# A change to a kernel

A Trainium2 kernel in raw Bass. Each change is traced through the code before it is run; then its result is given, and at the end why.

## The inputs

From the reference program:

~~~python
D_MODEL = 1024
BATCH = 1
SEQ = 1024
DEPTH = 1
N_FOX_HEADS = 8
FOX_HEAD_DIM = 64
FOX_WIDTH = N_FOX_HEADS * FOX_HEAD_DIM
N_DIFF_HEADS = 4
DIFF_QK_DIM = 64
DIFF_V_DIM = 2 * DIFF_QK_DIM
DIFF_QK_WIDTH = N_DIFF_HEADS * 2 * DIFF_QK_DIM
DIFF_WIDTH = N_DIFF_HEADS * DIFF_V_DIM
MIX_WIDTH = FOX_WIDTH + DIFF_WIDTH
IN_SIZES = (FOX_WIDTH, FOX_WIDTH, FOX_WIDTH, N_FOX_HEADS,
            DIFF_QK_WIDTH, DIFF_QK_WIDTH, DIFF_WIDTH)
IN_WIDTH = sum(IN_SIZES)
IN_SPLITS = tuple(int(v) for v in np.cumsum(IN_SIZES)[:-1])
ROPE_THETA = 500000.0
ROPE_DIM = DIFF_QK_DIM // 4
D_FF = 2816
FFN_RESIDUAL_WEIGHT = 0.5
Q_BLOCK = 128
RMS_EPS = 1e-6
DEPTH_2 = 2
CHUNK = 64
N_META = 16
EPS = 1e-6
N_EVEN = (DEPTH_2 + 1) // 2
N_ODD = DEPTH_2 // 2
CONV_W = 4
LRU_WIDTH = D_MODEL
LRU_BLOCKS = 4
LRU_BLOCK = LRU_WIDTH // LRU_BLOCKS
RG_LRU_C = 8.0
SSD_WIDTH = D_MODEL
SSD_HEAD_DIM = 64
SSD_HEADS = SSD_WIDTH // SSD_HEAD_DIM
SSD_GROUPS = 2
SSD_HPG = SSD_HEADS // SSD_GROUPS
def setup_inputs(seed=0):
    out = dict(first_inputs(seed))
    for name, value in second_inputs(seed + 1).items():
        if name != "x":
            out[name + "_2"] = value
    return out
def setup_inputs(seed=0):
    import zlib
    import numpy as np
    out = dict(_drawn_inputs(seed))
    spreads = {}
    factors = {'ffn1_post_g': 3.858,
     'mix_post_g': 3.456,
     'fox_forget_b': 8.0,
     'diff_lambda_q1': 8.0,
     'diff_subln_g': 4.391,
     'ffn2_pre_g': 5.502,
     'ffn2_post_g': 7.944,
     'lru_b_a_2': 8.0,
     'lru_b_x_2': 5.633,
     'ssd_d_2': 4.597,
     'ssd_norm_2': 2.852,
     'odd_norm_2': 3.24}
    for name, (base, spread) in spreads.items():
        noise = np.random.default_rng([zlib.crc32(name.encode()), seed]).standard_normal(out[name].shape)
        drawn = base * np.exp(spread * noise) if base else spread * noise
        out[name] = __import__('jax').numpy.asarray(drawn.astype(out[name].dtype))
    for name, factor in factors.items():
        out[name] = (out[name] * factor).astype(out[name].dtype)
    return out
~~~

## The kernel

This version passes the check below. Parts that the changes do not touch are left out, as marked.

~~~python
import itertools
import math
import concourse.bass as bass
from concourse import mybir
import numpy as np
D = 1024
T1 = 1024
META = 16
T2 = T1 + META
TK = 9 * 128
EPS = 1e-6
NEG = -1e30
HALVES = [(0, 512), (512, 1024)]
CHUNKS = [(0, 352), (352, 704), (704, 1040)]
# ... lines 15 to 56 left out
UNIT_AT = {name: n for n, name in enumerate(UNITS)}
# ... lines 58 to 62 left out
for _name, _w in [("ffn1_pre_g", 8), ("ffn1_post_g", 8), ("mix_pre_g", 8), ("mix_post_g", 8),
                  ("ffn2_pre_g", 8), ("ffn2_post_g", 8), ("even_norm_2", 8), ("odd_norm_2", 8),
                  ("final_norm_2", 8), ("lru_conv_w_2", 32), ("lru_conv_b_2", 8), ("lru_b_a_2", 8),
# ... lines 66 to 71 left out
MATS = ["ident", "ones", "rot"]
MATS2 = ["triu", "low", "ntri", "nones"]
class Sig:
    def __init__(self, handle, planned):
        self.h, self.planned, self.n, self.vals = handle, planned, 0, {}
    def up(self, key, by=1):
        self.n += by
        assert key not in self.vals
        self.vals[key] = self.n
        return self.h, by
    def val(self, key):
        return 1 if self.planned is None else self.planned[key]
class Sigs:
# ... lines 85 to 92 left out
    def up(self, name, key, by=1):
        return self[name].up(key, by)
# ... lines 95 to 102 left out
class Eng:
    def __init__(self, x, S, K):
        self.x, self.S, self.K = x, S, K
        self.seen, self.banks, self.held = {}, {}, {}
        self.nlate = self.nw = 0
    def wait_ge(self, name, key):
        sig = self.S[name]
        v = sig.val(key)
        if self.seen.get(name, 0) < v:
            self.seen[name] = v
            self.x.wait_ge(sig.h, v)
    def bank(self, b):
        for name, key in self.banks.get(b, ()):
            self.wait_ge(name, key)
class Buffers:
    def __init__(self, nc, ctx):
        self.nc = nc
        base = 16512
        at = self.at
# ... lines 122 to 142 left out
        f0 = o
        self.fxh, self.fxl = at("fxh", [8, T1], F32R, x0), at("fxl", [8, T1], F32R, x0 + 32768)
        self.rs1 = [at("rs1a", [256], F32, x0 + 65536), at("rs1b", [256], F32, f0 + 73728)]
        self.lam, self.lams = at("mlam", [256], F32, x0 + 65536), at("lams", [8], F32, f0 + 74752)
        self.acc = at("acc", [8, T1], F32, f0)
        self.hh, self.hl = at("hh", [4, T1], F32R, f0 + 32768), at("hl", [4, T1], F32R, f0 + 49152)
        self.t = [at(f"t{n}", [512], F32, f0 + off + 2048 * i)
                  for n, (off, i) in enumerate((off, i) for off in (65536, 57344, 40960) for i in range(4))]
        q0 = f0 + 32768
        self.ot = at("ot", [8, T1], F32, f0)
# ... lines 153 to 171 left out
        self.uh, self.ul = at("uh", [2, T2], F32R, f0), at("ul", [2, T2], F32R, f0 + 8320)
        self.yh, self.yl = at("yh", [2, T2], F32R, f0 + 16640), at("yl", [2, T2], F32R, f0 + 24960)
        self.lxin = [at("lxin0", [T2 + 8], F32, f0 + 33280), at("lxin1", [T2 + 8], F32, f0 + 70720)]
        self.lu = [at(f"lu{i}", [T2], F32, f0 + 37472 + 4160 * i) for i in range(2)]
        self.lb = [at(f"lb{i}", [T2], F32, f0 + 45792 + 4160 * i) for i in range(4)]
        self.lsm = at("lsm", [64], F32, f0 + 62432)
        self.lz = [at(f"lz{i}", [352], F32, f0 + 62688 + 1408 * i) for i in range(2)]
        self.lg = at("lg", [T2], F32, f0 + 66560)
        self.ldec, self.ltmp = at("ldec", [16], F32, f0 + 74784), at("ltmp", [64], F32, f0 + 47104)
# ... lines 181 to 188 stand in the diff
        self.sdt = at("sdt", [9, 16], F32, f0 + 62720)
        self.sxin = [at("sxin0", [T2 + 8], F32, f0 + 63296), at("sxin1", [T2 + 8], F32, r0)]
        self.scv = [at("scv0", [T2], F32, f0 + 67488), at("scv1", [T2], F32, r0 + 4192)]
        self.sz = [at(f"sz{i}", [352], F32, r0 + 8352 + 1408 * i) for i in range(2)]
        self.szin = [at(f"szin{i}", [T2], F32, f0 + 4160 * i) for i in range(8)]
        p = x0
# ... lines 195 to 216 left out
        many = iter(range(f0 + 33280, f0 + 33280 + 29 * 1408, 1408))
# ... lines 218 to 223 left out
        self.oot = at("oot", [8, T2], F32, f0)
        p = f0 + 33280
# ... lines 226 to 248 left out
    def at(self, name, shape, dt, off):
        return self.nc.alloc_sbuf_tensor_at(name, [128] + shape, dt, offset=off)
    def v(self, name, i=0):
        c = VEC[name] + i
        return self.vec[:, c:c + 1]
    def m(self, name):
        if name in MATS2:
            i = MATS2.index(name)
            return self.mat2[:, i * 128:(i + 1) * 128]
        i = MATS.index(name)
        return self.mat[:, i * 128:(i + 1) * 128]
    def bank(self, b, n=512, p0=0, p1=128):
        return self.ps[p0:p1, b * 512:b * 512 + n]
# ... lines 262 to 270 left out
    S, K = sp.S, sp.K
# ... lines 272 to 279 left out
    S, K = act.S, act.K
# ... lines 281 to 287 left out
def pool_units(pool, i):
    S, K = pool.S, pool.K
    while pool.nw <= min(i, NUNITS - 1):
        n = pool.nw
        pool.wait_ge("w_hi", n)
        pool.x.tensor_tensor(K.wlo[n % 3][:, :], K.raw[n % 2][:, :], K.whi[n % 3][:, :],
                             ALU.subtract).then_inc(*S.up("w_lo", n))
        pool.nw += 1
# ... lines 296 to 304 left out
def pe_product(pe, out, K, part, key, wait=None):
    S = pe.S
    for k in range(K):
# ... lines 308 to 313 left out
        if k == K - 1:
            last.then_inc(*S.up("pe_group", key))
# ... lines 316 to 320 left out
def dve_rsqrt(dve, K, tag, st, p, n, dim, factor):
    S = dve.S
    R, V = K.t[2 + 2 * p][:, 0:n], K.t[5][:, 0:n]
# ... lines 324 to 334 left out
class Late:
    def __init__(self, tag, c, pre, banks, dest, post=None, factor=1.0, ready=None, gates=(), xfree=(), back=None,
                 destfree=(), second=False):
# ... lines 338 to 340 left out
        self.second = second
        if second:
            c0, c1 = self.cols = CHUNKS[c]
# ... lines 344 to 362 left out
def even_tiles(K, c):
    return [(K.lr[c], 0, CHUNKS[c][1] - CHUNKS[c][0])]
def even_norms():
    return [Late("n4", c, "even_norm_2", (c, (5, 7, 0)[c]), even_tiles, "ffn2_post_g", 0.5,
                 lambda k, c=c: ("dve_acc", (2, 10, k, min(c, 1))), [("pe_group", ("d", 2, 9, 7, 1))],
                 [("pe_group", ("u", 2, 21, 1))],
                 destfree=[("pool_ffn", (2, 21, 1)), ("dve_ffn", ("us", 2, 21, 1))], second=True) for c in range(3)]
def norm_tiles(K, L, st):
    c0, c1 = L.cols if st else L.acols
    V, R = (K.lv[L.c], K.ly[L.c]) if L.second else (K.t[5 + 2 * L.c], K.t[4 + 2 * L.c])
    return V[:, 0:c1 - c0], R[:, 0:c1 - c0]
def rows_of(K, L, k):
    c0, c1 = L.cols
    return K.res[:, k, c0:c1] if L.second else K.res[:, k, META + c0:META + c1]
def high_of(K, L, k):
    c0, c1 = L.cols
    return (K.xh if L.second else K.fxh)[:, k, c0:c1]
# ... lines 380 to 385 stand in the diff
    else:
        e.wait_ge("late_y", (L.tag, k))
def act_square(act, L, st, k):
    S, K = act.S, act.K
    q = act.nlate
    act.nlate += 1
    if st:
        rows_ready(act, L, k)
        src = rows_of(K, L, k)
    else:
        act.wait_ge(*L.ready(k))
        src = K.acc[:, k, L.acols[0]:L.acols[1]]
    n = L.cols[1] - L.cols[0] if st else L.acols[1] - L.acols[0]
    if k == 0:
        for g in L.gates:
# ... lines 401 to 407 stand in the diff
    pe.nlate += 1
    b = L.banks[st]
    n = L.cols[1] - L.cols[0] if st else L.acols[1] - L.acols[0]
# ... lines 411 to 417 stand in the diff
        pe.banks[b] = [("late_root", (L.tag, st, "v"))]
def dve_variance(dve, L, st):
    S, K = dve.S, dve.K
    V, R = norm_tiles(K, L, st)
    dve.wait_ge("pe_late", (L.tag, st))
    if st and L.post is not None:
# ... lines 424 to 426 left out
def act_root(act, L, st):
    S, K = act.S, act.K
    V, R = norm_tiles(K, L, st)
# ... lines 430 to 435 left out
def dve_root(dve, L, st):
    S, K = dve.S, dve.K
    V, R = norm_tiles(K, L, st)
# ... lines 439 to 450 left out
    for i, (tile, o, n) in enumerate(pieces):
        key = (L.tag, 1, "r") if i == len(pieces) - 1 else (L.tag, 1, "r", i)
        dve.x.scalar_tensor_tensor(tile[:, 0:n], V[:, o:o + n], 1.5, R[:, o:o + n], ALU.add,
                                   ALU.mult).then_inc(*S.up("late_root", key))
def dve_apply(dve, L, k):
    S, K = dve.S, dve.K
    c0, c1 = L.acols
# ... lines 458 to 466 left out
    S, K = act.S, act.K
# ... lines 468 to 473 left out
    S, K = dve.S, dve.K
# ... lines 475 to 484 left out
    for L in norms:
# ... lines 486 to 489 left out
def pe_ffn(pe, f, norms, after):
    S, K = pe.S, pe.K
# ... lines 492 to 494 left out
        for c, (c0, c1) in enumerate(HALVES):
# ... lines 496 to 505 left out
        S.freed[ig] = "pe_group", ("g", f, j, 1)
        S.freed[iu] = "pe_group", ("u", f, j, 1)
    def down_group(b, c, ft, wh, wl):
        nonlocal nb
        c0, c1 = HALVES[c]
        pb = 4 + nb % 4
        nb += 1
        def part(k):
            o = k * 512 + ft % 4 * 128
            s = (2 * b + k) % 4
            return wh[:, o:o + 128], wl[:, o:o + 128], K.hh[:, s, c0:c1], K.hl[:, s, c0:c1]
# ... lines 517 to 521 left out
    def down(b):
        for h in range(2):
            i, wh, wl = pe_unit(pe, f"D{f}.{b}.{h}")
            for fi in range(4):
                for c in range(2):
                    down_group(b, c, 4 * h + fi, wh, wl)
# ... lines 528 to 544 left out
def ffn_places(e, f, gate_up, down_group, units, after):
# ... lines 546 to 550 left out
    for b in range(11):
        at_gate_up(2 * b)
        if b:
            for h in range(2):
                units(e, UNIT_AT[f"D{f}.{b - 1}.{h}"] + 1)
                for fi in range(4):
                    for c in range(2):
                        down_group(b - 1, c, 4 * h + fi)
# ... lines 559 to 568 left out
def act_ffn(act, f, norms, after):
    S, K = act.S, act.K
    def gate_up(j, c):
        c0, c1 = HALVES[c]
# ... lines 573 to 581 left out
        act.x.activation(K.hh[:, s, c0:c1], eb, ACT.Copy).then_inc(*S.up("act_ffn", ("hh", f, j, c)))
    ffn_places(act, f, gate_up, lambda b, c, ft: None, act_units, after)
def dve_ffn(dve, f, norms, after):
    S, K = dve.S, dve.K
    nb = 0
    def scaled(out, b, c, what, j):
        pieces = side_tiles(K, c)
        for i, (tile, o, n) in enumerate(pieces):
            key = (what, f, j, c) if i == len(pieces) - 1 else (what, f, j, c, i)
            dve.x.tensor_tensor(out[:, o:o + n], K.bank(b)[:, o:o + n], tile[:, 0:n],
                                ALU.mult).then_inc(*S.up("dve_ffn", key))
# ... lines 593 to 609 left out
        c0, c1 = HALVES[c]
# ... lines 611 to 614 left out
            dve.x.tensor_copy(acc, pp).then_inc(*S.up("dve_acc", (f, b, ft, c)))
        else:
            dve.x.tensor_tensor(acc, acc, pp, ALU.add).then_inc(*S.up("dve_acc", (f, b, ft, c)))
    ffn_places(dve, f, gate_up, down_group, lambda e, i: None, after)
def pool_ffn(pool, f, norms, after):
    S, K = pool.S, pool.K
    def gate_up(j, c):
        c0, c1 = HALVES[c]
        s = j % 4
        pool.wait_ge("act_ffn", ("hh", f, j, c))
        if j == 2 and c == 0:
            late_done(pool, norms)
        pool.x.tensor_tensor(K.hl[:, s, c0:c1], K.t[2 * c + 1][:, :], K.hh[:, s, c0:c1],
                             ALU.subtract).then_inc(*S.up("pool_ffn", (f, j, c)))
    ffn_places(pool, f, gate_up, lambda b, c, ft: None, pool_units, after)
def act_in(act, norms):
    S, K = act.S, act.K
    act_units(act, UNIT_AT["U1.0"])
    act.wait_ge("dve_lru", "e1")
    act.x.activation(K.ltmp[:, 8:16], K.ltmp[:, 8:16], ACT.Exp).then_inc(*S.up("act_lru", "e1"))
    for L in norms:
# ... lines 636 to 644 left out
    for L in norms:
# ... lines 646 to 727 left out
class IntoMixerPool:
# ... lines 729 to 734 left out
    def end(self):
        pool_units(self.pool, UNIT_AT["IN.24"] + 2)
# ... lines 737 to 785 left out
class IntoEvenDve:
# ... lines 787 to 795 left out
    def end(self):
# ... lines 797 to 819 left out
        K = dve.K
        dve.wait_ge("dve_lru", "n8")
        dve.x.tensor_copy(K.lsm[:, 32:48], K.ldec[:, :]).then_inc(*dve.S.up("dve_lru", "decay"))
        dve_first(dve, 0)
        for k in range(8):
            dve_apply(dve, d, k)
            if k:
# ... lines 827 to 836 stand in the diff
    def __init__(self, pool, norms):
        self.pool, self.norms = pool, norms
    def begin(self):
        pass
    def beside(self, ft):
        pass
    def end(self):
        pool, K = self.pool, self.pool.K
        pool_units(pool, UNIT_AT["E.8"])
        pool.wait_ge("pe_group", ("d", 2, 10, 7, 1))
        pool.wait_ge("dve_ffn", ("mul", 2, 21, 1))
        for ti in range(2):
            pool.x.memset(K.lxin[ti][:, 0:3], 0.0).then_inc(*pool.S.up("pool_lru", ("zero", ti)))
# ... lines 850 to 1028 left out
def pe_mixer(pe, norms, after):
    S, K = pe.S, pe.K
    PS = K.ps
    def gate(c):
        c0, c1 = HALVES[c]
# ... lines 1034 to 1038 left out
        S.freed[i] = "pe_group", ("gate", c)
    def project(t):
        for w, (which, u) in enumerate(MIX_PROJ):
# ... lines 1042 to 1059 left out
        c0, c1 = HALVES[0]
# ... lines 1061 to 1152 left out
            last = pe.x.matmul(PS[64 * i:64 * i + 64, 2560:3072], K.m("ones")[:, 0:64], sum_tile(K, t, c)[:, i, :])
# ... lines 1154 to 1170 left out
        c0, c1 = HALVES[c]
# ... lines 1172 to 1178 left out
    def var(t, c, r):
        pe.bank(2 * r)
        pe.wait_ge("act_mix", ("square", t, c))
        pe.x.matmul(K.bank(2 * r), K.m("ones"), K.mb[:, 0, :]).then_inc(*S.up("pe_mix", ("var", t, c)))
# ... lines 1183 to 1218 left out
    c0, c1 = HALVES[1]
# ... lines 1220 to 1226 left out
        S.freed[i] = "pe_group", ("out", f, 1)
        pe_out_step(pe, after, f)
    pe_out_end(pe, after)
def act_mixer(act, norms, after):
    S, K = act.S, act.K
    PS = K.ps
    late_done(act, norms)
    def project(t):
        for w, (which, u) in enumerate(MIX_PROJ):
# ... lines 1236 to 1295 left out
    def square(t, c):
        c0, c1 = HALVES[c]
        act.wait_ge("dve_mix", ("sum", t, c))
        act.x.activation(K.mb[:, 0, :], K.ot[:, t, c0:c1], ACT.Square).then_inc(*S.up("act_mix", ("square", t, c)))
    def var(t, c, r):
        R, V = K.mb[:, 0, :], K.mb[:, 1, :]
# ... lines 1302 to 1306 left out
        (c0, c1), (k0, k1) = HALVES[c], PARTS[p]
# ... lines 1308 to 1355 left out
def dve_mixer(dve, norms, after):
    S, K = dve.S, dve.K
    PS = K.ps
# ... lines 1359 to 1364 left out
    dve.x.tensor_scalar(K.mones[:, :], K.m("ones"), -1.0, None, ALU.mult).then_inc(*S.up("dve_mix", "ones"))
    for c, (c0, c1) in enumerate(HALVES):
# ... lines 1367 to 1374 left out
        for w, (which, u) in enumerate(MIX_PROJ):
# ... lines 1376 to 1396 left out
        c0, c1 = HALVES[0]
# ... lines 1398 to 1414 left out
        c0, c1 = HALVES[c]
# ... lines 1416 to 1422 left out
        c0, c1 = HALVES[c]
# ... lines 1424 to 1433 left out
        c0, c1 = HALVES[c]
# ... lines 1435 to 1446 left out
    def root(t, c):
        c0, c1 = HALVES[c]
        o = K.ot[:, t, c0:c1]
        R, V = K.mb[:, 0, :], K.mb[:, 1, :]
# ... lines 1451 to 1496 left out
    c0, c1 = HALVES[1]
# ... lines 1498 to 1502 left out
def pool_mixer(pool, A, norms):
    S, K = pool.S, pool.K
    pool.wait_ge("ld_meta", 0)
    for c, (c0, c1) in enumerate(((0, META + 512), (META + 512, T2))):
# ... lines 1507 to 1509 left out
    def project(t):
        for w, (which, u) in enumerate(MIX_PROJ):
            pool_units(pool, UNIT_AT[mixer_unit(t, u)] + 1)
            for c in range(2):
# ... lines 1514 to 1517 left out
                if c:
                    pool_units(pool, UNIT_AT[mixer_unit(t, u)] + 2)
                yield
    def rows():
        for f in range(8):
            pool_units(pool, UNIT_AT[f"OUT.{f}"] + 1)
# ... lines 1524 to 1547 left out
        c0, c1 = HALVES[c]
# ... lines 1549 to 1557 left out
        (c0, c1), (k0, k1) = HALVES[c], PARTS[p]
# ... lines 1559 to 1590 left out
    for f in range(8):
        pool_units(pool, UNIT_AT[f"OUT.{f}'"] + 1)
    pool_units(pool, UNIT_AT["OUT.7'"] + 2)
def even_places(e, first, conv_in, conv, out_rows, gate, recur, z_unit, finish=lambda g, tj: None):
    for g in range(4):
        if g:
            for ti in range(2):
                if (g, ti) != (1, 1):
                    conv_in(g, ti)
                conv(g, ti)
            gate(g, 0)
            for hh in range(2):
                out_rows(g - 1, hh)
# ... lines 1604 to 1610 left out
        finish(g, 1)
    z_unit(0)
    z_unit(1)
    for hh in range(2):
        out_rows(3, hh)
FIRST = ("E.0", "E.1", "E.8")
FIRST_BANK = {"E.0": (0, 1, 2), "E.1": (3, 4, 3), "E.8": (6, 5, 7)}
# ... lines 1618 to 1628 stand in the diff
    for c, (c0, c1) in enumerate(CHUNKS):
        b = banks[c]
        pe.bank(b)
        pe_product(pe, K.bank(b, c1 - c0), 8, eight(K, wh, wl, c0, c1), (name, c))
        pe.banks[b] = [freed(c)]
    S.freed[i] = "pe_group", (name, 2)
def gate_free(g, tj):
    if tj:
        return [("dve_conv", (2 * g, 3))]
    return [("dve_lru", ("gate", g - 1, 0))] if g else []
def pe_even(pe, norms):
    S, K = pe.S, pe.K
    def first():
        freed = {"E.0": lambda c: ("dve_lru", ("xin", 0, c)), "E.1": lambda c: ("dve_lru", ("xin", 1, c)),
                 "E.8": lambda c: ("dve_lru", ("silu", 0, 0, c))}
        for c, (c0, c1) in enumerate(CHUNKS):
            for name in FIRST:
                i, wh, wl = pe_unit(pe, name)
                b = FIRST_BANK[name][c]
# ... lines 1648 to 1658 left out
    def conv_in(g, ti):
        tile = 2 * g + ti
        pe_unit3(pe, f"E.{tile}", conv_banks(ti), lambda c: ("dve_lru", ("xin", tile, c)))
    def gate(g, tj):
        pe_unit3(pe, f"E.{8 + 2 * g + tj}", gate_banks(g, tj), lambda c: ("dve_lru", ("silu", g, tj, c)))
    def recur(g, tj):
# ... lines 1665 to 1669 left out
        for which in range(2):
            for c, (c0, c1) in enumerate(CHUNKS):
# ... lines 1672 to 1676 left out
                pe_product(pe, K.bank(b, c1 - c0), 2, part, ("L", g, tj, which, c))
                pe.banks[b] = [("act_lru", ("sig", g, tj, which, c))]
        if tj:
            S.freed[i] = "pe_group", ("L", g, 1, 1, 2)
    def out_rows(g, hh):
        i, wh, wl = pe_unit(pe, f"EO.{g}.{hh}")
        for tj in range(2):
# ... lines 1684 to 1690 stand in the diff
                pe.bank(b)
                pe_product(pe, K.bank(b, c1 - c0), 2, part, ("EO", g, 4 * hh + fi, c))
                pe.banks[b] = [("dve_rows", (g, 4 * hh + fi, c))]
        S.freed[i] = "pe_group", ("EO", g, 4 * hh + 3, 2)
    def z_unit(k):
        pe_unit3(pe, f"E.{16 + k}", conv_banks(k), lambda c: ("dve_z", (k, c)))
    even_places(pe, first, conv_in, lambda g, ti: None, out_rows, gate, recur, z_unit)
def act_even(act, norms):
    S, K = act.S, act.K
# ... lines 1700 to 1702 left out
    def sigmoid(g, tj, c):
        c0, c1 = CHUNKS[c]
        act.wait_ge("dve_lru", ("gs", g, tj, c))
        act.x.activation(K.bank(gate_banks(g, tj)[c], c1 - c0), gate_tile(K, tj)[:, c0:c1],
                         ACT.Sigmoid).then_inc(*S.up("act_lru", ("sg", g, tj, c)))
    def first():
# ... lines 1709 to 1712 left out
        conv(0, 0)
        act_units(act, UNIT_AT["L.0"])
        conv(0, 1)
# ... lines 1716 to 1720 left out
    def conv(g, ti):
        tile = 2 * g + ti
        act.wait_ge("dve_conv", (tile, 3))
        if g:
            act.wait_ge("pe_group", ("L", g - 1, 1, 1, 2))
        act.x.activation(K.uh[:, ti, :], K.lu[ti][:, :], ACT.Copy).then_inc(*S.up("act_lru", ("uh", g, ti)))
# ... lines 1727 to 1732 left out
    def recur(g, tj):
        tile = 2 * g + tj
        act_units(act, UNIT_AT[f"L.{g}"] + 1)
        for which, dst, bname in ((0, R_, "lru_b_a_2"), (1, I_, "lru_b_x_2")):
            if (g, tj) != (0, 0):
                pg, pt = (g, 0) if tj else (g - 1, 1)
                act.wait_ge("dve_lru", ("ir" if which == 0 else "scan", pg, pt))
            for c, (c0, c1) in enumerate(CHUNKS):
# ... lines 1741 to 1745 left out
        act.wait_ge("dve_lru", "decay")
# ... lines 1747 to 1753 left out
        act.wait_ge("dve_lru", ("clip", g, tj))
# ... lines 1755 to 1758 left out
        act.wait_ge("dve_lru", ("half", g, tj))
        act.x.activation(R_, R_, ACT.Exp, scale=0.5).then_inc(*S.up("act_lru", ("mult", g, tj)))
    def finish(g, tj):
        act.wait_ge("dve_lru", ("gate", g, tj))
# ... lines 1763 to 1765 left out
    def out_rows(g, hh):
        act_units(act, UNIT_AT[f"EO.{g}.{hh}"] + 1)
        act_units(act, UNIT_AT[f"EO.{g}.{hh}"] + 2)
    def z_unit(k):
        nonlocal nz
        act_units(act, UNIT_AT[f"E.{16 + k}"] + 1)
        for c, (c0, c1) in enumerate(CHUNKS):
            z = K.lzs[nz % 2][:, 0:c1 - c0]
            act.wait_ge("dve_z", (k, c))
            act.x.activation(z, z, ACT.Silu).then_inc(*S.up("act_z", (k, c)))
            nz += 1
        act_units(act, UNIT_AT[f"E.{16 + k}"] + 2)
# ... lines 1778 to 1783 stand in the diff
                        ALU.add).then_inc(*S.up("dve_conv", (key, 0)))
    for k in range(1, 4):
        dve.wait_ge("dve_conv", (key, k - 1))
        dve.x.scalar_tensor_tensor(out, x[:, k:k + T2], K.v(wname, nw * k + tile), out, ALU.mult,
                                   ALU.add).then_inc(*S.up("dve_conv", (key, k)))
class Decay:
    def __init__(self, dve):
        self.dve, self.S, self.n = dve, dve.S, 0
        K = dve.K
        self.L, self.E1, self.Z, self.Z2 = [K.ltmp[:, 8 * i:8 * i + 8] for i in range(4)]
        self.AC, self.N8 = K.ldec[:, 0:8], K.ldec[:, 8:16]
        self.lam = K.vec[:, VEC["lru_lambda_2"]:VEC["lru_lambda_2"] + 8]
    def step(self, i):
        self.n += 1
        i.then_inc(*self.S.up("dve_lru", ("decay", self.n)))
        self.dve.wait_ge("dve_lru", ("decay", self.n))
    def begin(self):
        dve, step, S, L, E1, Z, Z2, AC = self.dve, self.step, self.S, self.L, self.E1, self.Z, self.Z2, self.AC
        step(dve.x.tensor_scalar(L, self.lam, -1.0, None, ALU.mult))
        dve.x.tensor_tensor(E1, L, self.lam, ALU.min).then_inc(*S.up("dve_lru", "e1"))
# ... lines 1804 to 1809 left out
    def end(self):
        dve, step, S, L, Z, Z2, AC = self.dve, self.step, self.S, self.L, self.Z, self.Z2, self.AC
# ... lines 1812 to 1817 left out
        dve.x.tensor_scalar(self.N8, AC, -1.0, None, ALU.mult).then_inc(*S.up("dve_lru", "n8"))
def dve_xin(dve, g, ti, c, b):
    S, K = dve.S, dve.K
    tile = 2 * g + ti
    c0, c1 = CHUNKS[c]
    dve.wait_ge("pe_group", (f"E.{tile}", c))
    if g:
        dve.wait_ge("dve_conv", (tile - 2, 3))
        if ti == 0:
            dve.wait_ge("dve_lru", ("gate", g - 1, 1))
    dve.x.tensor_tensor(K.lxin[ti][:, 3 + c0:3 + c1], K.bank(b, c1 - c0), K.lr[c][:, 0:c1 - c0],
                        ALU.mult).then_inc(*S.up("dve_lru", ("xin", tile, c)))
def dve_gate(dve, g, tj, c):
    S, K = dve.S, dve.K
    c0, c1 = CHUNKS[c]
# ... lines 1833 to 1835 left out
    dve.x.tensor_tensor(gate_tile(K, tj)[:, c0:c1], K.bank(gate_banks(g, tj)[c], c1 - c0), K.lr[c][:, 0:c1 - c0],
                        ALU.mult).then_inc(*S.up("dve_lru", ("gs", g, tj, c)))
# ... lines 1838 to 1841 left out
def dve_first(dve, c):
    dve_first_root(dve, c)
    for ti in range(2):
        dve_xin(dve, 0, ti, c, FIRST_BANK[f"E.{ti}"][c])
    dve_gate(dve, 0, 0, c)
def dve_even(dve, norms):
    S, K = dve.S, dve.K
    R_, I_, A_, L_ = (t[:, :] for t in K.lb)
    nz = 0
    def silu(g, tj, c):
        G = gate_tile(K, tj)
        c0, c1 = CHUNKS[c]
        dve.wait_ge("act_lru", ("sg", g, tj, c))
        dve.x.tensor_tensor(G[:, c0:c1], K.bank(gate_banks(g, tj)[c], c1 - c0), G[:, c0:c1],
                            ALU.mult).then_inc(*S.up("dve_lru", ("silu", g, tj, c)))
    def first():
# ... lines 1858 to 1868 stand in the diff
        for c in range(3):
            dve_xin(dve, g, ti, c, conv_banks(ti)[c])
    def conv(g, ti):
        tile = 2 * g + ti
        for c in range(3):
            dve.wait_ge("dve_lru", ("xin", tile, c))
        if g:
            dve.wait_ge("pool_lru", ("iu", g - 1, ti))
            dve.wait_ge("pool_lru", ("ul", g - 1, ti))
        dve_conv4(dve, K.lu[ti][:, :], K.lxin[ti], "lru_conv_w_2", 8, "lru_conv_b_2", tile, tile)
# ... lines 1879 to 1883 left out
    def recur(g, tj):
        dve.wait_ge("act_lru", ("tanh", g, tj))
        dve.x.tensor_scalar(L_, L_, 1e-18, None, ALU.max).then_inc(*S.up("dve_lru", ("clip", g, tj)))
        dve.wait_ge("act_lru", ("ln1", g, tj))
        dve.x.tensor_tensor(R_, R_, L_, ALU.subtract).then_inc(*S.up("dve_lru", ("half", g, tj)))
        dve.wait_ge("pool_lru", ("iu", g, tj))
        dve.wait_ge("act_lru", ("mult", g, tj))
        dve.x.tensor_tensor(I_, I_, R_, ALU.mult).then_inc(*S.up("dve_lru", ("ir", g, tj)))
        dve.wait_ge("dve_lru", ("ir", g, tj))
        dve.x.tensor_tensor_scan(L_, A_, I_, 0.0, ALU.mult, ALU.add).then_inc(*S.up("dve_lru", ("scan", g, tj)))
        dve.wait_ge("dve_lru", ("scan", g, tj))
        dve.x.tensor_tensor(L_, L_, gate_tile(K, tj), ALU.mult).then_inc(*S.up("dve_lru", ("gate", g, tj)))
# ... lines 1896 to 1902 stand in the diff
    def z_unit(k):
        nonlocal nz
        for c, (c0, c1) in enumerate(CHUNKS):
            if nz >= 2:
                dve.wait_ge(f"st_z{nz % 2}", nz - 2)
            dve.wait_ge("pe_group", (f"E.{16 + k}", c))
            dve.x.tensor_tensor(K.lzs[nz % 2][:, 0:c1 - c0], K.bank(conv_banks(k)[c], c1 - c0), K.lr[c][:, 0:c1 - c0],
                                ALU.mult).then_inc(*S.up("dve_z", (k, c)))
            nz += 1
    even_places(dve, first, conv_in, conv, out_rows, gate, recur, z_unit)
def pool_even(pool, A, norms):
    S, K = pool.S, pool.K
    nz = 0
    def first():
        late_done(pool, norms)
        pool_units(pool, UNIT_AT["E.3"])
        conv(0, 0)
        pool_units(pool, UNIT_AT["L.0"])
        conv(0, 1)
    def conv_in(g, ti):
        pool_units(pool, UNIT_AT[f"E.{2 * g + ti}"] + 1)
        pool_units(pool, UNIT_AT[f"E.{2 * g + ti}"] + 2)
    def conv(g, ti):
        pool.wait_ge("act_lru", ("uh", g, ti))
        pool.x.tensor_tensor(K.ul[:, ti, :], K.lu[ti][:, :], K.uh[:, ti, :],
                             ALU.subtract).then_inc(*S.up("pool_lru", ("ul", g, ti)))
    def gate(g, tj):
        pool_units(pool, UNIT_AT[f"E.{8 + 2 * g + tj}"] + 1)
        if not tj:
            pool_units(pool, UNIT_AT[f"L.{g}"] + 1)
    def recur(g, tj):
        pool_units(pool, UNIT_AT[f"L.{g}"] + 1)
        if tj:
            pool_units(pool, UNIT_AT[f"L.{g}"] + 3)
# ... lines 1937 to 1942 stand in the diff
    def out_rows(g, hh):
        pool_units(pool, UNIT_AT[f"EO.{g}.{hh}"] + 1)
        pool_units(pool, UNIT_AT[f"EO.{g}.{hh}"] + 2)
    def z_unit(k):
        nonlocal nz
        pool_units(pool, UNIT_AT[f"E.{16 + k}"] + 1)
        for c, (c0, c1) in enumerate(CHUNKS):
# ... lines 1950 to 1952 left out
        pool_units(pool, UNIT_AT[f"E.{16 + k}"] + 2)
    even_places(pool, first, conv_in, conv, out_rows, gate, recur, z_unit)
# ... lines 1955 to 1964 left out
def pe_ssd_in(pe):
    S, K = pe.S, pe.K
    PS = K.ps
    held = []
    def flush():
        k = held.pop(0)
        src = K.scv[k % 2] if k < 8 else None
        pe.wait_ge("act_ssd", ("silu", k))
        for part in range(3):
# ... lines 1974 to 1976 left out
            for j, (t0, n) in enumerate(bs):
                s_ = src[:, t0:t0 + n] if k < 8 else K.sbc[:, k - 8, t0:t0 + n]
# ... lines 1979 to 1981 left out
    for k in range(12):
        pe_unit3(pe, f"E.{24 + k}", (0, 1, 2), lambda c: ("dve_ssd", ("xin", k, c)))
# ... lines 1984 to 2001 left out
def act_ssd_in(act):
    S, K = act.S, act.K
    nz = 6
    for k in range(12):
# ... lines 2006 to 2011 left out
        act.wait_ge("dve_conv", (("s", k), 3))
        act.x.activation(C_ if k < 8 else K.sbc[:, k - 8, :], C_, ACT.Silu).then_inc(*S.up("act_ssd", ("silu", k)))
        if k in Z_AT:
            z = Z_AT[k]
            act_units(act, UNIT_AT[f"E.{16 + z}"] + 1)
            for c, (c0, c1) in enumerate(CHUNKS):
# ... lines 2018 to 2035 left out
def dve_ssd_in(dve):
    S, K = dve.S, dve.K
    PS = K.ps
# ... lines 2039 to 2050 left out
    for k in range(12):
# ... lines 2052 to 2060 left out
        if k >= 2:
            dve.wait_ge("dve_conv", (("s", k - 2), 3))
        for c, (c0, c1) in enumerate(CHUNKS):
            dve.wait_ge("pe_group", (f"E.{24 + k}", c))
            dve.x.tensor_tensor(X_[:, 3 + c0:3 + c1], K.bank(c, c1 - c0), K.sr[c][:, 0:c1 - c0],
                                ALU.mult).then_inc(*S.up("dve_ssd", ("xin", k, c)))
        dve.wait_ge("dve_ssd", ("xin", k, 2))
# ... lines 2068 to 2072 left out
        if k in Z_AT:
            z = Z_AT[k]
            for c, (c0, c1) in enumerate(CHUNKS):
# ... lines 2076 to 2087 left out
    for c, (c0, c1) in enumerate(CHUNKS):
# ... lines 2089 to 2129 left out
def pool_ssd_in(pool, A):
    S, K = pool.S, pool.K
# ... lines 2132 to 2139 left out
    for k in range(12):
        pool_units(pool, UNIT_AT[f"E.{24 + k}"] + 1)
        pool_units(pool, UNIT_AT[f"E.{24 + k}"] + 2)
        if k in Z_AT:
            z = Z_AT[k]
            pool_units(pool, UNIT_AT[f"E.{16 + z}"] + 1)
            for c, (c0, c1) in enumerate(CHUNKS):
# ... lines 2147 to 2150 left out
            pool_units(pool, UNIT_AT[f"E.{16 + z}"] + 2)
    pool_units(pool, UNIT_AT["E.36"] + 1)
    pool_units(pool, UNIT_AT["E.36"] + 2)
    pool.wait_ge("dve_ssd", ("dt", 2))
    pool.x.dma_start(K.mat2[:, :], A["mat2"]).then_inc(*S.up("ld_mat2", 0, 16))
    pool_units(pool, UNIT_AT["EB.2"])
SCAN = [(c, g) for c in range(9) for g in range(2)]
def scan_places(front, load, turn, back):
    late, prev = [], None
    for item in SCAN + [None]:
        if item:
            front(*item)
            if item[1] and item[0]:
                load(item[0] - 1)
# ... lines 2165 to 2170 left out
        prev = item
    turn(late.pop(0))
def pe_scan(pe):
    S, K = pe.S, pe.K
    PS = K.ps
# ... lines 2176 to 2180 left out
    pe.x.matmul(PS[:, 288:432], K.m("ones"), K.sad[:, :]).then_inc(*S.up("pe_ssd", "ex"))
# ... lines 2182 to 2234 left out
def act_scan(act):
    S, K = act.S, act.K
    PS = K.ps
# ... lines 2238 to 2248 left out
    def turn(c):
# ... lines 2250 to 2252 left out
        for half in range(2):
            b = 6 + half
            src = r3(PS[:, b * 512:b * 512 + 512], 4)[:, :, 0:n]
            act.wait_ge("pe_ssd", ("turn", c, half))
            act.x.activation(K.res[:, 4 * half:4 * half + 4, t0:t0 + n], src,
                             ACT.Copy).then_inc(*S.up("act_ssd", ("turn", c, half)))
    scan_places(front, lambda k: None, turn, lambda c, g: None)
def dve_scan(dve):
    S, K = dve.S, dve.K
    PS = K.ps
# ... lines 2263 to 2309 left out
    S, K = pool.S, pool.K
# ... lines 2311 to 2336 left out
    S, K = sp.S, sp.K
# ... lines 2338 to 2351 left out
EB_AT = {item: n for n, item in enumerate(EB_ORDER)}
# ... lines 2353 to 2355 left out
Q_SUMS = {(1, 0): [(2, k) for k in (5, 6, 7)]}
ODD_SUMS = [x for place in EB_SUMS.values() for x in place] + Q_SUMS[1, 0]
ODD_SUM_AT = {item: n for n, item in enumerate(ODD_SUMS)}
def columns(c):
    c0, c1 = CHUNKS[c]
# ... lines 2361 to 2370 left out
def pe_even_out(pe):
    S, K = pe.S, pe.K
    scan_end(pe)
    def gated_sum(c, k):
# ... lines 2375 to 2378 left out
        pe.x.matmul(K.bank(6 + grp, columns(c)[2]), K.m("ones"), gated_square(K, c, k), start=k % 4 == 0,
# ... lines 2380 to 2387 left out
    for f, c in EB_ORDER:
        c0, c1, w = columns(c)
        i, wh, wl = pe_unit(pe, f"EB.{f}")
        part = eight(K, wh, wl, c0, c1)
        wait = paced(c) if f == 0 else None
# ... lines 2393 to 2402 left out
        for item in EB_SUMS.get((f, c), ()):
            pe_odd_sum(pe, *item)
def pe_odd_sum(pe, c, k):
    S, K = pe.S, pe.K
# ... lines 2407 to 2410 left out
    pe.x.matmul(K.bank(b, columns(c)[2]), K.m("ones"), odd_square(K, c, k), start=k == 0, stop=k == 7,
                skip_group_check=True).then_inc(*S.up("pe_odd_sum", (c, k)))
    pe.banks[b] = [("odd_root", (c, "v"))]
def act_root_of(act, name, tag, R, V):
    S = act.S
    act.wait_ge(f"{name}_root", (*tag, "v"))
    act.x.activation(R, V, ACT.Ln).then_inc(*S.up(f"{name}_rs", (*tag, "ln")))
    act.wait_ge(f"{name}_rs", (*tag, "ln"))
    act.x.activation(R, R, ACT.Exp, scale=-0.5).then_inc(*S.up(f"{name}_rs", tag))
def dve_root_of(dve, name, tag, R, V):
    S = dve.S
# ... lines 2422 to 2430 left out
def odd_tiles(K, c):
    w = columns(c)[2]
    return K.nr[c][:, 0:w], K.gv[c % 2][:, 0:w]
def act_even_out(act):
    S, K = act.S, act.K
    scan_end(act)
    exp_ln(act)
    def operand(c, k):
        c0, c1, w = columns(c)
# ... lines 2440 to 2445 left out
        act.x.activation(gated_square(K, c, k), y, ACT.Square).then_inc(*S.up("gated_sq", (c, k)))
    def root(c, grp):
        act_root_of(act, "gated", (c, grp), *gated_tiles(K, c, grp))
# ... lines 2449 to 2457 left out
    for item in EB_SUMS[5, 0] + EB_SUMS[7, 0] + EB_SUMS[6, 1]:
        act_odd_square(act, *item)
    act_root_of(act, "odd", (0,), *odd_tiles(K, 0))
    for item in EB_SUMS[7, 1]:
        act_odd_square(act, *item)
    for k in range(8):
        act_odd_high(act, 0, k)
    act_units(act, UNIT_AT["Q.24"])
    for item in EB_SUMS[6, 2]:
# ... lines 2467 to 2478 stand in the diff
    n = ODD_SUM_AT[c, k]
    act.wait_ge("dve_eb", ("add", k, c))
    if n >= SQUARES:
        act.wait_ge("pe_odd_sum", ODD_SUMS[n - SQUARES])
    else:
        act.wait_ge("pe_gated", (2, 7))
    act.x.activation(odd_square(K, c, k), K.res[:, k, c0:c1], ACT.Square).then_inc(*S.up("odd_sq", (c, k)))
def act_odd_high(act, c, k):
    S, K = act.S, act.K
    c0, c1, w = columns(c)
# ... lines 2489 to 2491 left out
def dve_even_out(dve):
    S, K = dve.S, dve.K
    scan_end(dve)
    def gate(c, k):
        c0, c1, w = columns(c)
# ... lines 2497 to 2500 left out
        c0, c1, w = columns(c)
# ... lines 2502 to 2527 left out
        c0, c1, w = columns(c)
# ... lines 2529 to 2532 left out
    def odd_variance(c):
        dve.wait_ge("pe_odd_sum", (c, 7))
        if c == 2:
            dve.wait_ge("odd_root", (0, "r"))
        elif c < 2:
            dve.wait_ge("gated_root", (2, c, "r"))
        dve.x.tensor_scalar(odd_tiles(K, c)[1], K.bank(6 + c % 2, columns(c)[2]), 1.0 / D, EPS, ALU.mult,
                            ALU.add).then_inc(*S.up("odd_root", (c, "v")))
    def apply(c, k):
        c0, c1, w = columns(c)
# ... lines 2543 to 2545 left out
        dve.x.scalar_tensor_tensor(K.et[4 + k % 4][:, 0:w], K.res[:, k, c0:c1], K.v("odd_norm_2", k), odd_tiles(K, c)[0],
                                   ALU.mult, ALU.mult).then_inc(*S.up("odd_y", (c, k)))
    def odd_low(c, k):
        c0, c1, w = columns(c)
# ... lines 2550 to 2555 left out
    def odd_norm(c, between):
        dve_root_of(dve, "odd", (c,), *odd_tiles(K, c))
        for k in range(8):
            apply(c, k)
            if k:
                odd_low(c, k - 1)
            if k in between:
                between[k]()
        odd_low(c, 7)
# ... lines 2565 to 2585 left out
        for f in range(3):
            add(f, c)
    for f, c in EB_ORDER[9:19]:
        both(f, c)
    odd_variance(0)
    both(6, 1)
    odd_norm(0, {3: lambda: both(7, 1), 7: lambda: both(5, 2)})
# ... lines 2593 to 2600 stand in the diff
    for c, (c0, c1) in enumerate(CHUNKS):
        pool.wait_ge("gated_lo", (c, 7))
        pool.wait_ge("gated_sq", (c, 7))
        pool.x.dma_start(K.res[:, :, c0:c1], A["rs"][:, :, c0:c1]).then_inc(*S.up(f"back_e{c}", 0, 16))
    pool_units(pool, UNIT_AT["Q.26"])
def _odd_items():
    out = []
    for t in range(8):
        for ci in range(3):
            top = (CHUNKS[ci][1] - 1) // 128
# ... lines 2611 to 2616 left out
def odd_geometry(it):
    n, t, ci, kb, top = it
    c0, c1 = CHUNKS[ci]
# ... lines 2620 to 2678 left out
def odd_gates(e):
    e.wait_ge("spill", "odd")
# ... lines 2681 to 2687 left out
def pe_odd(pe):
    S, K = pe.S, pe.K
    PS = K.ps
    for c, (c0, c1) in enumerate(CHUNKS):
        for k in range(3):
# ... lines 2693 to 2700 left out
            for item in Q_SUMS.get((k, c), ()):
                pe_odd_sum(pe, *item)
    for k in range(3, 8):
        pe_unit3(pe, f"Q.{24 + k}", range(3 * (k % 2), 3 * (k % 2) + 3), lambda c: ("act_odd", ("g", k, c)))
    def project(t):
        for which, w in ODD_PROJ:
            i, wh, wl = pe_unit(pe, f"Q.{8 * w + t}")
            for c, (c0, c1) in enumerate(CHUNKS):
# ... lines 2709 to 2718 left out
                last.then_inc(*S.up("pe_prj", ("odd", t, which, c)))
                pe.banks[b] = [("act_prj" if which == "v" else "dve_prj", ("odd", t, which, c))]
                yield
            S.freed[i] = "pe_prj", ("odd", t, which, 2)
    def turn(t, part):
# ... lines 2724 to 2726 left out
        pe.wait_ge("act_prj", ("odd", t, "v", 2))
# ... lines 2728 to 2732 left out
    def rows():
        c0, c1 = CHUNKS[0]
# ... lines 2735 to 2750 left out
    def z(it):
        n, t, ci, kb, top = it
        c0, c1, s0, x0, x1 = odd_geometry(it)
# ... lines 2754 to 2756 left out
        pe.wait_ge("dve_prj", ("odd", t, "k", 2))
        pe.wait_ge("dve_prj", ("odd", t, "q", ci))
# ... lines 2759 to 2773 left out
        c0, c1, s0, x0, x1 = odd_geometry(it)
# ... lines 2775 to 2796 left out
        c0, c1, s0, x0, x1 = odd_geometry(it)
# ... lines 2798 to 2827 left out
def act_odd(act):
    S, K = act.S, act.K
    def silu(k, c):
        c0, c1 = CHUNKS[c]
# ... lines 2832 to 2849 left out
    def project(t):
        for which, w in ODD_PROJ:
# ... lines 2852 to 2854 left out
            for c, (c0, c1) in enumerate(CHUNKS):
# ... lines 2856 to 2858 left out
                act.wait_ge("pe_prj", ("odd", t, which, c))
# ... lines 2860 to 2867 left out
                act.x.activation(dst[:, c0:c1], K.bank(odd_bank(t, w, c), c1 - c0), ACT.Copy,
                                 scale=scale).then_inc(*S.up("act_prj", ("odd", t, which, c)))
# ... lines 2870 to 2877 left out
        c0, c1, s0, x0, x1 = odd_geometry(it)
# ... lines 2879 to 2885 left out
        c0, c1, s0, x0, x1 = odd_geometry(it)
# ... lines 2887 to 2893 left out
        c0, c1, s0, x0, x1 = odd_geometry(it)
# ... lines 2895 to 2897 left out
    def part(c, p):
        (c0, c1), (k0, k1) = CHUNKS[c], PARTS[p]
        act.wait_ge("dve_odd", ("o", chunk_last(k1 - 1, c)))
        act.wait_ge("pe_prj", ("odd", 7, "q", 2))
# ... lines 2902 to 2920 left out
def dve_odd(dve):
    S, K = dve.S, dve.K
    PS = K.ps
# ... lines 2924 to 2930 left out
    def project(t):
        for which, w in ODD_PROJ:
            hi, lo = {"q": (K.oqh, K.oql), "k": (K.okh[t % 2], K.okl[t % 2]), "v": (None, None)}[which]
            for c, (c0, c1) in enumerate(CHUNKS):
                for k in range(7):
                    yield
                if which != "v":
                    dve.wait_ge("act_prj", ("odd", t, which, c))
                    dve.x.scalar_tensor_tensor(lo[:, c0:c1], K.bank(odd_bank(t, w, c), c1 - c0), 0.125 if which == "q" else 1.0,
                                               hi[:, c0:c1], ALU.mult,
                                               ALU.subtract).then_inc(*S.up("dve_prj", ("odd", t, which, c)))
# ... lines 2942 to 2957 left out
        c0, c1, s0, x0, x1 = odd_geometry(it)
# ... lines 2959 to 2966 left out
        c0, c1, s0, x0, x1 = odd_geometry(it)
# ... lines 2968 to 2973 left out
        c0, c1, s0, x0, x1 = odd_geometry(it)
# ... lines 2975 to 2979 left out
        c0, c1, s0, x0, x1 = odd_geometry(it)
# ... lines 2981 to 2986 left out
        c0, c1 = CHUNKS[ci]
# ... lines 2988 to 3016 left out
def pool_odd(pool, A):
    S, K = pool.S, pool.K
    for k in range(8):
# ... lines 3020 to 3023 left out
        if k == 0:
            for c in range(3):
                pool.wait_ge("odd_lo", (c, 7))
            pool.x.dma_start(A["rs"], K.res[:, :, :]).then_inc(*S.up("spill", "odd", 16))
# ... lines 3028 to 3035 left out
        for which, w in ODD_PROJ:
# ... lines 3037 to 3046 left out
        c0, c1, s0, x0, x1 = odd_geometry(it)
# ... lines 3048 to 3051 left out
        (c0, c1), (k0, k1) = CHUNKS[c], PARTS[p]
# ... lines 3053 to 3056 left out
        c0, c1 = CHUNKS[c]
# ... lines 3058 to 3109 left out
    S, K = dve.S, dve.K
    c0, c1 = CHUNKS[c]
# ... lines 3112 to 3116 left out
    S, K = pe.S, pe.K
# ... lines 3118 to 3141 left out
def act_final(act):
    S, K = act.S, act.K
    odd_end(act)
    for what, arg in LAST:
# ... lines 3146 to 3148 left out
        elif what == "square":
# ... lines 3150 to 3156 left out
            act.x.activation(last_square(K, ci, k, c1 - c0), K.oot[:, k, c0:c1],
                             ACT.Square).then_inc(*S.up("act_last", (ci, k)))
        elif what == "root":
            c0, c1 = CUTS[arg]
            R = K.t[2 + 2 * (arg % 2)][:, 0:c1 - c0]
# ... lines 3162 to 3166 left out
def dve_final(dve):
    S, K = dve.S, dve.K
    odd_end(dve)
    for what, arg in LAST:
# ... lines 3171 to 3177 left out
        elif what == "apply":
# ... lines 3179 to 3181 left out
            R = K.t[2 + 2 * (ci % 2)][:, 0:c1 - c0]
# ... lines 3183 to 3191 left out
    S, K = sp.S, sp.K
    for ci, (c0, c1) in enumerate(CUTS):
# ... lines 3194 to 3214 left out
    S, K = act.S, act.K
# ... lines 3216 to 3219 left out
    for c, (c0, c1) in enumerate(HALVES):
# ... lines 3221 to 3240 left out
def dve_program(dve):
    S, K = dve.S, dve.K
# ... lines 3243 to 3246 left out
    for n, (out, src) in enumerate(((K.idb, K.m("ident")), (K.cmb, K.t[0][:, 0:128]), (K.smb, K.t[0][:, 128:256]))):
        dve.x.tensor_copy(out[:, :], src).then_inc(*S.up("dve_const", n))
# ... lines 3249 to 3270 left out
    S, K = pool.S, pool.K
    norms = in_norms(), mix_norms(), out_norms(), even_norms()
    for c, (c0, c1) in enumerate(HALVES):
# ... lines 3274 to 3291 left out
        K = Buffers(nc, ctx)
# ... lines 3293 to 3298 left out
        S = Sigs(lambda name: ctx.enter_context(nc.semaphore(name)), plan)
# ... lines 3300 to 3316 left out
    K, N = w.shape
# ... lines 3318 to 3338 left out
    put("E", _tiles(w))
# ... lines 3340 to 3393 left out
    I = {k: np.asarray(a) for k, a in inputs.items()}
# ... lines 3395 to 3419 left out
~~~

## The check

Each version is built for the chip and then run in the instruction-level simulator with its race detector on. The run must end, and the outputs must be finite and agree with the reference within bounds. A version can fail by a data race, a semaphore race, a deadlock, NaN or inf, wrong values, a read of memory that it has not written, or a refusal by the build. The simulator fills memory that was never written with NaN and refuses most reads of bytes that still belong to an earlier tile. The race detector takes semaphore waits and drains, with what follows from them, as order. Queue order serves between TensorE's matmuls and transposes, except in the row-tile case below; on another engine it does not order a compute instruction's write after an earlier compute instruction's read, whatever the distance. It also counts as data races, when nothing orders them, two engines on one PSUM bank and 32-partition quadrant, reads included; two matmuls from different row tiles of one tiling mode into one bank and quadrant; and two Pool instructions in which different Q7 cores both read or both write the same 16 partitions, the cores being counted from each operand's start partition. A wait on an engine's compute instruction covers its earlier compute instructions. Most reads of SBUF or PSUM bytes last written under another tensor's name are refused, padding included.

## Change 1, to the kernel above

~~~diff
--- before.py
+++ after.py
@@ -181,8 +181,9 @@
         self.lzs = [at(f"lzs{i}", [352], F32, f0 + 1408 * i) for i in range(2)]
         self.lr = [self.rs0] + self.lz
         self.sr = [self.rs0, at("sr1", [352], F32, f0 + 71648), at("sr2", [352], F32, f0 + 73056)]
-        self.lv = [self.t[5], at("lv1", [512], F32, f0 + 49152), at("lv2", [512], F32, f0 + 53248)]
-        self.ly = [self.t[4], at("ly1", [512], F32, f0 + 51200), at("ly2", [512], F32, f0 + 55296)]
+        self.lq = [at(f"lq{i}", [352], F32, f0 + o) for i, o in enumerate((45792, 47200, 60800))]
+        self.lv = [self.t[5], at("lv1", [352], F32, f0 + 50016), at("lv2", [352], F32, f0 + 51424)]
+        self.ly = [self.t[4], at("ly1", [352], F32, f0 + 52832), at("ly2", [352], F32, f0 + 54240)]
         self.sx = at("sx", [9, 1024], F32, f0)
         self.sbc = at("sbc", [4, T2], F32, f0 + 36864)
         self.sbt = at("sbt", [9, 256], F32, f0 + 53504)
@@ -380,6 +381,8 @@
 def low_of(K, L, k):
     c0, c1 = L.cols
     return (K.xl if L.second else K.fxl)[:, k, c0:c1]
+def square_tile(K, L, q):
+    return K.lq[q % 3] if L.second else K.t[8 + q % 3]
 def rows_ready(e, L, k):
     if L.post is None:
         e.wait_ge(f"ld_x{L.c}{k // 2}", 0)
@@ -401,7 +404,7 @@
             act.wait_ge(*g)
     if q >= 3:
         act.wait_ge("pe_late", q - 3)
-    act.x.activation(K.t[8 + q % 3][:, 0:n], src, ACT.Square).then_inc(*S.up("late_sq", q))
+    act.x.activation(square_tile(K, L, q)[:, 0:n], src, ACT.Square).then_inc(*S.up("late_sq", q))
 def pe_square(pe, L, st, k):
     S, K = pe.S, pe.K
     q = pe.nlate
@@ -411,7 +414,7 @@
     pe.wait_ge("late_sq", q)
     if k == 0:
         pe.bank(b)
-    pe.x.matmul(K.bank(b, n), K.m("ones"), K.t[8 + q % 3][:, 0:n], start=k == 0, stop=k == 7,
+    pe.x.matmul(K.bank(b, n), K.m("ones"), square_tile(K, L, q)[:, 0:n], start=k == 0, stop=k == 7,
                 skip_group_check=True).then_inc(*S.up("pe_late", q))
     if k == 7:
         S["pe_late"].vals[(L.tag, st)] = S["pe_late"].n
@@ -827,10 +830,13 @@
                 dve_low(dve, d, k - 1)
             if k == 2:
                 dve_variance(dve, b, 1)
+            if k in (1, 3):
+                dve_conv_rows(dve, k // 2, 0)
             if k == 4:
                 dve_root(dve, b, 1)
         dve_low(dve, d, 7)
         dve_first(dve, 1)
+        dve_conv_rows(dve, 0, 1)
         dve_variance(dve, d, 1)
         dve_root(dve, d, 1)
 class IntoEvenPool:
@@ -1618,11 +1624,11 @@
 def gate_banks(g, tj):
     if tj:
         return 6, 7, 2
-    return (FIRST_BANK["E.8"], (0, 1, 2), (3, 4, 5), (3, 4, 5))[g]
+    return (3, 4, 5) if g else FIRST_BANK["E.8"]
 def conv_banks(ti):
     return (0, 1, 2) if ti else (3, 4, 5)
-def rows_bank(hh, fi, c):
-    return (0, 1, 2, 6, 7)[(12 * hh + 3 * fi + c + 1) % 5]
+def rows_bank(g, hh, fi, c):
+    return ((3, 4, 5, 6, 7) if g == 3 else (0, 1, 2, 6, 7))[(12 * hh + 3 * fi + c + 1) % 5]
 def pe_unit3(pe, name, banks, freed):
     S, K = pe.S, pe.K
     i, wh, wl = pe_unit(pe, name)
@@ -1684,7 +1690,7 @@
             pe.wait_ge("pool_lru", ("yl", g, tj))
         for fi in range(4):
             for c, (c0, c1) in enumerate(CHUNKS):
-                b = rows_bank(hh, fi, c)
+                b = rows_bank(g, hh, fi, c)
                 def part(k):
                     o = k * 512 + fi * 128
                     return wh[:, o:o + 128], wl[:, o:o + 128], K.yh[:, k, c0:c1], K.yl[:, k, c0:c1]
@@ -1778,6 +1784,19 @@
     even_places(act, first, conv_in, conv, out_rows, gate, recur, z_unit, finish)
 def gate_tile(K, tj):
     return K.lxin[0][:, 3:3 + T2] if tj else K.lg[:, :]
+def dve_conv_rows(dve, tile, c):
+    S, K = dve.S, dve.K
+    c0, c1 = CHUNKS[c]
+    x, out = K.lxin[tile], K.lu[tile][:, c0:c1]
+    def key(k):
+        return (tile, k) if c == 2 else (tile, k, c)
+    dve.wait_ge("dve_lru", ("xin", tile, c))
+    dve.x.tensor_scalar(out, x[:, c0:c1], K.v("lru_conv_w_2", tile), K.v("lru_conv_b_2", tile), ALU.mult,
+                        ALU.add).then_inc(*S.up("dve_conv", key(0)))
+    for k in range(1, 4):
+        dve.wait_ge("dve_conv", key(k - 1))
+        dve.x.scalar_tensor_tensor(out, x[:, c0 + k:c1 + k], K.v("lru_conv_w_2", 8 * k + tile), out, ALU.mult,
+                                   ALU.add).then_inc(*S.up("dve_conv", key(k)))
 def dve_conv4(dve, out, x, wname, nw, bname, tile, key):
     S, K = dve.S, dve.K
     dve.x.tensor_scalar(out, x[:, 0:T2], K.v(wname, tile), K.v(bname, tile), ALU.mult,
@@ -1858,11 +1877,12 @@
         late_done(dve, norms)
         dve_first_root(dve, 2)
         dve_xin(dve, 0, 0, 2, FIRST_BANK["E.0"][2])
-        conv(0, 0)
+        dve_conv_rows(dve, 0, 2)
+        dve_conv_rows(dve, 1, 1)
+        dve_xin(dve, 0, 1, 2, FIRST_BANK["E.1"][2])
+        dve_conv_rows(dve, 1, 2)
         silu(0, 0, 0)
         silu(0, 0, 1)
-        dve_xin(dve, 0, 1, 2, FIRST_BANK["E.1"][2])
-        conv(0, 1)
         dve_gate(dve, 0, 0, 2)
         silu(0, 0, 2)
     def conv_in(g, ti):
@@ -1896,7 +1916,7 @@
     def out_rows(g, hh):
         for fi in range(4):
             for c, (c0, c1) in enumerate(CHUNKS):
-                b = rows_bank(hh, fi, c)
+                b = rows_bank(g, hh, fi, c)
                 r = K.res[:, 4 * hh + fi, c0:c1]
                 dve.wait_ge("pe_group", ("EO", g, 4 * hh + fi, c))
                 dve.x.tensor_tensor(r, r, K.bank(b, c1 - c0), ALU.add).then_inc(*S.up("dve_rows", (g, 4 * hh + fi, c)))
@@ -1937,6 +1957,8 @@
         I_ = K.lb[1][:, :]
         pool.wait_ge("act_lru", ("sig", g, tj, 1, 2))
         pool.x.tensor_tensor(I_, I_, K.lu[tj][:, :], ALU.mult).then_inc(*S.up("pool_lru", ("iu", g, tj)))
+        if not tj:
+            pool_units(pool, UNIT_AT[f"L.{g}"] + 2)
         pool.wait_ge("act_lru", ("yh", g, tj))
         pool.x.tensor_tensor(K.yl[:, tj, :], K.lb[3][:, :], K.yh[:, tj, :],
                              ALU.subtract).then_inc(*S.up("pool_lru", ("yl", g, tj)))
@@ -2467,12 +2489,13 @@
         act_odd_square(act, *item)
     act_units(act, UNIT_AT["Q.25"])
     act_root_of(act, "odd", (1,), *odd_tiles(K, 1))
+    for item in Q_SUMS[1, 0]:
+        act_odd_square(act, *item)
     act_units(act, UNIT_AT["Q.26"])
     for k in range(8):
         act_odd_high(act, 1, k)
-    for item in Q_SUMS[1, 0]:
-        act_odd_square(act, *item)
-    act_root_of(act, "odd", (2,), *odd_tiles(K, 2))
+        if k == 5:
+            act_root_of(act, "odd", (2,), *odd_tiles(K, 2))
 def act_odd_square(act, c, k):
     S, K = act.S, act.K
     c0, c1, w = columns(c)
@@ -2593,8 +2616,7 @@
     both(6, 2)
     odd_variance(1)
     both(7, 2)
-    odd_norm(1, {})
-    odd_variance(2)
+    odd_norm(1, {5: lambda: odd_variance(2)})
     odd_norm(2, {})
 def pool_even_out(pool, A):
     S, K = pool.S, pool.K
~~~

### Trace

1. Hunks in order.
 - Buffers: new `lq0..2` (352 fp32) at f0+45792, 47200, 60800; `lv1/lv2/ly1/ly2` shrink to 352 and move to 50016, 51424, 52832, 54240.
 - `square_tile`: late squares of `second` norms use `lq[q % 3]` instead of `t[8 + q % 3]`, in `act_square` and `pe_square`.
 - `IntoEvenDve.end`: `dve_conv_rows` (tile 0, c 0) at k=1, (1,0) at k=3, (0,1) after `dve_first(1)`.
 - `gate_banks`: g=1, tj=0 goes from (0,1,2) to (3,4,5). `rows_bank` takes g; g=3 uses 3..7.
 - `pe_even.out_rows` and `dve_even.out_rows` pass g.
 - New `dve_conv_rows`, semaphore `dve_conv`; `dve_even.first` is reordered.
 - `pool_even.recur`: `pool_units(L.g + 2)` for tj=0 before `yl`.
 - `act_even_out` and `dve_even_out`: squares (2,5..7), root 2 and variance 2 come earlier.

2. Bytes of the new tiles. lq0 45792-47200, lq1 47200-48608, lv1 50016-51424, lv2 -52832, ly1 -54240, ly2 -55648. lv0 is `t[5]` at 59392 and a 352-wide use ends at 60800, exactly where lq2 starts; lq2 ends at 62208, below `lsm` at 62432. `lu0` is 37472-41632 and `lu1` 41632-45792, so no square tile touches them. With the old t8..t10 (40960-47104) the early convolution would have collided; both square sides changed together. The st=1 widths are 352, 352, 336. The `acols` definition is left out; the ready key of c=0 needs only half 0.

3. Are lq writes safe against the FFN? `hh` slot 3 is 45056-49152 and `hl` slots 2 and 3 are 57344-65536. Down 10 reads slots (20+k)%4 = 0 and 1; down 9 reads 2 and 3. The norm's gate is `("pe_group", ("d", 2, 9, 7, 1))`, taken at k==0. lq0 and lq1 lie in hh slot 3, lq2 in hl slots 2/3: closed by that gate. `ltmp` (47104) overlaps lq0/lq1, but it also lies in hh slot 3, and `act_in` consumes its Exp stage near U1.0. The rest of Decay is placed in left-out lines, but any live ltmp would already be destroyed by hh.

4. lv1, lv2, ly1, ly2 lie in hl slots 0/1, which down 10 reads. The first write of lv1 and lv2 is the c=1 or c=2 variance, after `pe_late` of the eighth square, whose source waits `dve_acc (2,10,7,1)`, which follows down 10's last group; ly1 and ly2 are first written by ACT's Ln, which waits for that variance. Closed.

5. Square rotation: `act.wait_ge("pe_late", q - 3)` is unchanged, and q%3 picks the same lq three squares later. Later `lb0` (45792-49952) and `lb3` overwrite lq; the sigmoid into lb0 waits for L products, issued after all late squares on the PE queue, and those need `uh`, hence `dve_conv (0,3)` after the last root. Closed.

6. `dve_conv_rows` by hand. c=0: x[0:352] up to x[3:355]; xin c=0 writes columns 3..354 and the Pool memset columns 0..2. c=1: x[352:704] to x[355:707]; xin c=1 writes 355..706 and c=0 supplied 352..354. c=2: x[704:1040] to x[707:1043]; xin writes to 1042. Each call waits xin(tile,c), a cumulative count covering the lower chunks. Each tap waits `key(k - 1)`, so the in-place accumulation needs no trust in DVE order; the Trainium skill's page on VectorE warns that a same-engine read after write is not safe by the drain.

7. Are columns 0..2 ordered before the early read? `pool_lru ("zero", ti)` is raised in `IntoEvenPool.end`. The old `conv`, `dve_conv4`, `dve_xin` and `first` contain no wait on it, and the FIRST weights are made by Pool before the memset, so no weight chain orders it. The old version passes, so a wait stands in left-out lines: candidates are the beginning of `IntoEvenDve.end`, `dve_first_root`, the head of `dve_gate`, or `late_done`. The first three run before k=1, unless restricted to a later chunk; `late_done` is generic over norms and used by the FFN. The deciding line is left out; this stays a residual risk, not a finding.

8. WAR on lu0/lu1: they lie in hh slots 1 to 3. Waiting `("pe_group", ("E.0", 0))` covers all earlier PE reads, down 10 included. Tile 1 likewise through E.1. Closed.

9. `dve_conv` keys: order is (0,·,0), (1,·,0), (0,·,1), (0,k), (1,·,1), (1,k). Keys (0,0,0) and (0,0) differ, so the duplicate assertion holds. ACT waits (0,3), then (1,3); both are the last increment for their tile. `gate_free` (0,3) means all reads of lxin0 by tile 0. Closed.

10. `first` reorder: xin(1,2) needs E.1 c=2 in bank 3, which PE enters after xin(1,0). It needs no silu. ACT `conv(0,0)` and `conv(0,1)` now get inputs earlier; silu(0,0,0/1) wait `sg`, whose gs come from `dve_first(0)` and `(1)`. No cycle.

11. Banks. g=1: conv_in(1,0) uses 3,4,5, freed by xin(2,c), which DVE does before gate(1,0): the pattern g=2 and 3 already have. PE, ACT and DVE take banks from the same function. `pe.bank(b)` waits the last reader. g=3: z_unit(0) in 3,4,5 is freed by `dve_z`, before the rows on DVE too. Afterwards E.24 in 0,1,2 follows `dve_z`. `flush` waits `act_ssd silu`, which follows `dve_conv (("s",k),3)` and so all rows. The Trainium skill's PSUM page asks for ordering by bank and quadrant; these waits give it.

12. `pool_units(L.g + 2)`: this needs `w_hi` of L.g+2, whose slot was L.g-1, released before L.g. Would ACT produce it only after something needing yl(g,0) or iu(g,1)? L.g stays held until `("L", g, 1, 1, 2)`, so of three slots only L.g+1 and L.g+2 can be resident; gate(g,1) on ACT presumably covers `E.{9+2g}` + 1 as Pool's does. yl(g,0) feeds PE out_rows(g), which comes later. ACT's unit lines and the unit list are left out, but no printed wait makes a cycle.

13. Even-out. ACT after root 1 does squares (2,5..7): they need add(5..7,2), which DVE does before `odd_norm(1)`. A rotating wait may need PE sum (2,5), placed after Q.25 c=0; `act_units(Q.25)` precedes it, Pool can serve Q.25 before its Q.26 wait, and chunk 0 operands are complete. PE does the sums before Q.26 c=0, so moving the squares ahead of `act_units(Q.26)` is free.

14. DVE at k=5: apply(5), low(4), then variance(2) waits sum (2,7), fed by those squares, and `(0, "r")` for gv[0]. ACT runs high(1,5), which needs only y(1,5), then root 2, waiting `(2, "v")`. DVE goes on to apply(6) without root 2. `nr[2]` and `gv[0]` are distinct from c=1's `nr[1]` and `gv[1]`. Had root 2 stood before high(1,4), low(4) would have cycled; it does not.

15. Weighing. No printed line gives a failure. The riskiest new access is the early read of lxin columns 0..2, whose Pool wait is in a left-out line that probably precedes it; for the new lu writes the line that closes is `dve.wait_ge("pe_group", (f"E.{tile}", c))` in `dve_xin`. Second is the Pool unit wait. The forecast is a pass; if it fails, a data race on the zeroed columns comes first.

Verdict before the run: it passes the check (chance of passing: 80 in 100).

### Result

The version passed the check. It also gave the right result on a Trainium2 chip.

## Why change 1 passed

A near version failed with a data race:

~~~text
RaceCondition: Single-core race (core 0)
WRITE(lq2_142) without proper synchronization with prior op READ(hl_75) which is PE instruction #9573, but this WRITE is only synchronized with PE instructions through #9558.
Prior Instruction I-11081 :  PE Matmult out=[dt.float32@ps_set+3584:[[4096, 128], [1, 512]]] in=[dt.float32r@hl_75_set:[[4096, 128], [1, 512]], dt.float32r@whi0_58_set+384:[[1024, 128], [1, 128]]] start_tensor_calc=False stop_tensor_calc=False tile_size=(128, 128) tile_position=(0, 0) 
[cut]
~~~

From that version to this one:

~~~diff
--- before.py
+++ after.py
@@ -182,5 +182,5 @@
         self.lr = [self.rs0] + self.lz
         self.sr = [self.rs0, at("sr1", [352], F32, f0 + 71648), at("sr2", [352], F32, f0 + 73056)]
-        self.lq = [at(f"lq{i}", [352], F32, f0 + 45792 + 1408 * i) for i in range(3)]
+        self.lq = [at(f"lq{i}", [352], F32, f0 + o) for i, o in enumerate((45792, 47200, 60800))]
         self.lv = [self.t[5], at("lv1", [352], F32, f0 + 50016), at("lv2", [352], F32, f0 + 51424)]
         self.ly = [self.t[4], at("ly1", [352], F32, f0 + 52832), at("ly2", [352], F32, f0 + 54240)]
~~~

The tightest place is the new square ring. Down 10 of the second FFN reads slots (20 + k) % 4, that is 0 and 1, of `hh` and `hl`, while the first late squares may start behind `("pe_group", ("d", 2, 9, 7, 1))`. That gate frees slots 2 and 3 only.

From f0, `hh` slot 3 is 45056 to 49152, `hl` slots 0 and 1 are 49152 to 57344, and slots 2 and 3 are 57344 to 65536. The offsets `(45792, 47200, 60800)` put `lq0` and `lq1` in `hh` slot 3, and `lq2` (60800 to 62208) in `hl` slots 2 and 3, past the 352 columns used of `t[5]`.

The near version's `45792 + 1408 * i` put `lq2` at 48608 to 50016, 864 bytes into `hl` slot 0. Its message names that pair: a write of `lq2` against PE #9573, which reads the first 512 columns of `hl`, with order only through #9558. That #9573 belongs to down 10 is likely, from the slot.

The rule is the checker's, shown by the message: a write needs a wait covering another engine's earlier read. The slot arithmetic comes from the code. The separate run on trn2 gave the right result.

The trace in hindsight. The forecast was right. Step 3 decided it: it set the three `lq` ranges against the slots that down 10 still reads, and closed them with the gate on down 9. Step 4 separately closed the variance tiles, which do lie in `hl` slots 0 and 1. 

Step 7 rested on left-out lines for the order of the zeroed columns. The pass settles that the simulator finds that order, though not which line gives it. Step 12 guessed at ACT's unit lines ("presumably"), and step 13 leaned on unprinted waits; the completed run settles that neither hangs. Step 3's remark on the rest of Decay also rested on left-out lines.

To carry over. When scratch tiles move into a ring buffer that a matmul group still reads, compute each tile's start and end in bytes against the slots the gate has freed, the last tile of an evenly spaced series above all.
